# A change to a kernel

A Trainium2 kernel in raw Bass. Each change is traced through the code before it is run; then its result is given, and at the end why.

## The inputs

From the reference program:

~~~python
D_MODEL = 2048
BATCH = 1
SEQ = 256
DEPTH = 1
DEC_BATCH = 8
DEC_SEQ = 8
PAST_LEN = 256
PAGE_SIZE = 128
MIX_W = D_MODEL
NSA_W = MIX_W // 2
POOL_W = MIX_W - NSA_W
HEAD_DIM = 64
N_HEADS = NSA_W // HEAD_DIM
N_KV = 4
GROUP = N_HEADS // N_KV
KV_W = N_KV * HEAD_DIM
CMP_BLOCK = 32
CMP_STRIDE = 16
SEL_BLOCK = 64
SEL_TOP = 16
WINDOW = 512
Q_BLOCK = 64
POOL_SIZES = (2, 4, 8, 16)
N_POOL = len(POOL_SIZES)
POOL_GW = POOL_W // N_POOL
POOL_BUF = max(POOL_SIZES) - 1
PEER_HEADS = 8
PEER_QDIM = 256
N_KEYS = 128
N_EXPERTS = N_KEYS * N_KEYS
PEER_TOPK = 16
PEER_TBLOCK = 128
IN_COLS = NSA_W + 3 * 2 * KV_W + 3 * N_HEADS + POOL_W
EPS = 1e-6
NEG = -1e30
FORCE_BONUS = 1e4
kernel_name = 'hymba_nsa_pool_peer_step'
~~~

The reference program's inputs, by name, type and shape:

~~~text
x_prompt: float32 [1, 256, 2048]
x_sample: float32 [8, 8, 2048]
cache_kv_cmp: float32 [20, 128, 2, 4, 64]
cache_kv_slc: float32 [20, 128, 2, 4, 64]
cache_kv_win: float32 [8, 256, 2, 4, 64]
state_pool: float32 [8, 15, 1024]
page_table: int32 [8, 2]
c_prompt: float32 [1, 2048]
c_sample: float32 [8, 2048]
w_ada: float32 [2048, 12288]
b_ada: float32 [12288]
g_norm1: float32 [2048]
g_norm2: float32 [2048]
w_in: float32 [2048, 3632]
w_out: float32 [2048, 2048]
g_qnorm: float32 [64]
g_knorm: float32 [3, 64]
cmp_pe: float32 [2, 32, 4, 64]
w_cmp: float32 [2, 4, 32, 64, 64]
w_pool: float32 [4, 256, 256]
pool_scale: float32 [1024]
peer_wq: float32 [2048, 2048]
peer_subkeys: float32 [2, 8, 128, 128]
peer_u: float32 [16384, 2048]
peer_v: float32 [16384, 2048]
~~~

## The kernel

This version passes the check below. Parts that the changes do not touch are left out, as marked.

~~~python
import numpy as np
import concourse.bass as bass
from concourse import mybir
from contextlib import ExitStack
F32 = mybir.dt.float32
I32 = mybir.dt.int32
U32 = mybir.dt.uint32
ALU = mybir.AluOpType
ACT = mybir.ActivationFunctionType
X_AXIS = mybir.AxisListType.X
D = 2048
NK = D // 128
TP = 256
DB, DT = 8, 8
TS = DB * DT
TOK = TP + TS
TILES = 3
# ... lines 18 to 22 left out
POOL_W = D - NSA_W
# ... lines 24 to 33 left out
COL_U = COL_GL + 3 * NH
PH, PK, TOPK = 8, 128, 16
HP = 2 * PH
HH = PH // 2
EPS = 1e-6
SC_QK = HD ** -0.5
MASKED = -1e30
SLOT = 2096
N_PHYS = (DB * (PAST // PAGE) * 5) // 4
WORDS = 53208
# ... lines 44 to 50 stand in the diff
def constants():
    c = np.zeros((128, C_N), np.float32)
    p = np.arange(128)
    c[p, C_ID + p] = 1.0
    c[:, C_BLK:C_BLK + 128] = (p[:, None] // 64 == p[None, :] // 64) / 64.0
    for j in range(4):
        for b in range(DB):
            c[32 * j + b, C_SELF + b] = c[32 * j + b, C_SELF + DB + b] = 1.0
        c[32 * j + DB, C_SELF + 2 * DB] = 1.0
        c[32 * j + DB, C_SELT:C_SELT + 128] = 1.0
# ... lines 61 to 83 left out
    s_row, t_row = slopes[rows // DT], rows % DT
    bs = np.full((128, DB, PAST + TS), MASKED, np.float64)
    bcs = np.full((128, DB, NS_C), MASKED, np.float64)
    for b in range(DB):
        bs[:, b, :PAST] = -inv * s_row[:, None] * (PAST + t_row[:, None] - np.arange(PAST)[None])
        dn = t_row[:, None] - np.arange(DT)[None]
        bs[:, b, PAST + b * DT:PAST + (b + 1) * DT] = np.where(dn >= 0, -inv * s_row[:, None] * dn, MASKED)
        bcs[:, b, b * NC_:(b + 1) * NC_] = -inv * s_row[:, None] * (PAST + t_row[:, None] - pos_c[None])
    pool = np.zeros((128, 4, 3 * 128 + 128), np.float32)
    for i, w in enumerate(POOL_SIZES):
        for t in range(TP):
            cnt = min(w, t + 1)
            for s in range(max(0, t - w + 1), t + 1):
# ... lines 97 to 99 left out
                elif s < 128:
# ... lines 101 to 115 left out
def build(nc, I, O, scratch):
    ctx = ExitStack()
    with ctx:
        arena = ctx.enter_context(nc.sbuf_tensor("arena", [128, WORDS], F32))
        PS = ctx.enter_context(nc.psum_tensor("PS", [128, 8, 512], F32))
        parked = nc.dram_tensor("parked_rows", (128, D), F32).ap()
        def sem(name):
            return ctx.enter_context(nc.semaphore(name))
        def view(at, *dims):
            n = int(np.prod(dims))
            v = arena[:, at:at + n]
            if len(dims) == 1:
                return v
            names = "abcde"[:len(dims)]
            return v.rearrange(f"p ({' '.join(names)}) -> p {' '.join(names)}",
                               **{k: d for k, d in zip(names[1:], dims[1:])})
        R_H2, R_W, R_Z2, R_H = 6 * SLOT, 7 * SLOT, 11 * SLOT, 12 * SLOT
# ... lines 133 to 139 left out
        ident, blk = cst[:, C_ID:C_ID + 128], cst[:, C_BLK:C_BLK + 128]
# ... lines 141 to 152 left out
        eid = view(early_at, TILES, PH, TOPK).bitcast(I32)
        gw = view(early_at + 384, TILES, PH, TOPK)
        dots = view(early_at + 768, TILES, 128)
        eid_s = eid[:, 2].rearrange("p a b -> p (a b)")[:, 0:64]
# ... lines 157 to 170 left out
        mod = keep(6, SECTION)
        mod_at = at[0] - 6 * SECTION
# ... lines 173 to 177 left out
        sq_junk = view(R_H + 2048, D)
        X = view(R_X, TILES, D)
        CT = view(R_X, 8, DB, 128)
        CTp = view(R_CT, 8, (TP + CMP_BLOCK) // 2)
        cin = view(39616, D)
# ... lines 183 to 188 left out
        WC = [view(R_W, NKV, CMP_BLOCK // 2, HD), view(R_W + 4096, NKV, CMP_BLOCK // 2, HD)]
        cpage = view(R_W + 8192, 4, 512)
# ... lines 191 to 195 left out
        poolB0, DTt0, g2b = view(R_A + 3584, 4, 144), view(R_A + 4160, 8, 128), view(R_A + 5184, SECTION)
# ... lines 197 to 199 left out
        biasP0, WP0 = view(R_W, NH, 128), view(R_W + 2048, 4, 2, POOL_GW)
        GB_0, X1_0 = view(R_W + 4096, D), view(R_W + 6144, D)
        H2_0 = view(R_H2, D)
        H2T_0, QPT_0 = view(R_A, NK, 128), view(R_A + 2048, NK, 128)
        Z1, Z2 = view(R_A, IN_COLS), view(R_Z2, IN_COLS)
# ... lines 205 to 208 left out
        poolB12, past_u = view(R_W, 4, 256), view(R_W + 1024, POOL_W)
        WP12, DTt12 = view(R_W + 2048, 4, 2, POOL_GW), view(R_W + 4096, 8, 192)
        biasP, Pp, PTp = view(R_S, NH, 256), view(R_W, 2, 2, 512), view(R_W + 5632, 2, 1280)
        biasS, biasCS = view(R_W + 5632, DB, PAST + TS), view(R_S + 4096, DB, NS_C)
        kpage = [view(R_A + 1024 * i, 2, 2, KVW) for i in range(3)]
        vpage = [view(R_W + 1024 * i, 2, 2, KVW) for i in range(2)]
        KTb, Ps, PTs = view(R_Z2, 2, 2, 2, 256), view(R_Z2 + 2048, 2, 760), view(R_W + 2048, 2, 7 * 128)
        X1_12 = view(R_A, 2, D)
        GB_12 = [view(R_Z2, 2, 2 * SECTION), view(R_S + 4096, 2, 2 * SECTION)]
        X1_0b = view(R_S + 4096, D)
        H2_12 = view(26688, 2, D)
        H2T_12 = view(R_Z2, NK, 192)
        QPT_12 = view(R_W, HP, 256)
        GB2 = view(R_S, 2, D)
# ... lines 223 to 229 stand in the diff
        def h2(t):
            return H2_0 if t == 0 else H2_12[:, t - 1]
        def scratch_of(group):
            if group == 0:
                sc, k = view(R_S, 1, HP, PK), R_S + 2048
            else:
                sc, k = view(R_W + 4096, 2, HP, PK), R_W + 8192
            cand, onehot, k = k, k + 1024, k + 2048
            return dict(sc=sc, cand=view(cand, HH, TOPK, TOPK), onehot=view(onehot, HH, TOPK, TOPK),
# ... lines 239 to 242 left out
        N_SLOT = 8 + 4 + 3 + 1
# ... lines 244 to 281 left out
        s_parkx, s_backx = sem("x1_parked"), sem("x1_back")
        s_ob = sem("out_tile0_bank")
        s_gp, s_gb, s_x1 = sem("gate1_psum"), sem("gate1"), sem("x1_ready")
        s_sq2, s_ms2, s_rt2 = sem("squares2"), sem("mean_sq2"), sem("root2")
        s_g2in, s_m2, s_h2 = sem("g_norm2_in"), sem("mod2_psum"), sem("h2_ready")
        s_ht, s_htA = sem("h2_T_psum"), sem("h2_T")
        s_g2p, s_g2 = sem("gate2_psum"), sem("gate2")
        s_qA = sem("peer_q")
        s_skp, s_skc = sem("subkeys_T_psum"), sem("subkeys_T")
# ... lines 291 to 297 stand in the diff
        s_dotp, N_DOTP = s_scp, 4 + N_SCORES
        s_dotx, N_DOTX = s_x1, 4 + 2
        s_stage, s_dots, s_gelu = sem("dots_staged"), sem("dots_ready"), sem("gelu_ready")
        s_diag, s_prow = sem("row_weights_spread"), sem("row_used_by_pe")
        s_facc, s_fold, s_y = sem("acc_ready"), sem("folded"), sem("y_ready")
        s_yst = [sem("y_tile0_stored"), sem("y_stored")]
        dve_chain = sem("dve_chain")
        n_link = [0]
        def link(ins):
# ... lines 307 to 309 left out
        def wait(eng, s, n):
            if n > 0:
                eng.wait_ge(s, n)
# ... lines 313 to 332 left out
        index = {p: i for i, p in enumerate(pieces)}
        slot_at = [k * SLOT for k in range(7)] + [R_Z2] + [R_W + k * SLOT for k in range(4)] + [R_S, R_S + 2048, R_S + 4096] + [R_H]
# ... lines 335 to 346 left out
        count, arrived, former, last_in = [0] * (N_SLOT - 4), [], [], [-1] * N_SLOT
        for i, p in enumerate(pieces):
# ... lines 349 to 352 left out
            former.append(last_in[k])
# ... lines 354 to 356 left out
        def used(eng, *piece):
            eng.wait_ge(s_free, index[piece] + 1)
# ... lines 359 to 363 left out
        def load_piece(eng, i):
            kind, n, c = (*pieces[i], 0)[:3]
            dst, done = slot(i), s_piece[slot_number(i)]
            wait(eng, s_free, former[i] + 1)
            if kind == "ada":
                eng.dma_start(dst[:, 0:D], I["w_ada"][rows_of(c), n * D:(n + 1) * D]).then_inc(done, 16)
            elif kind == "ia":
                eng.dma_start(dst[:, 0:W_A], I["w_in"][rows_of(n), 0:W_A]).then_inc(done, 16)
            elif kind == "ib":
                eng.dma_start(dst[:, 0:W_B], I["w_in"][rows_of(n), W_A:IN_COLS]).then_inc(done, 16)
            elif kind == "wq":
                eng.dma_start(dst[:, 0:D], I["peer_wq"][rows_of(n), :]).then_inc(done, 16)
            elif kind == "wq0":
                quad = dst[:, 0:D].rearrange("p (c n) -> p c n", c=4)
                eng.dma_start(quad, wq_rows[:, 4 * c:4 * c + 4, n * SECTION:(n + 1) * SECTION]).then_inc(done, 16)
            elif kind == "out" and n >= 8:
                eng.dma_start(dst[:, 0:D], I["w_out"][rows_of(n), :]).then_inc(done, 16)
            elif kind == "out":
                for gi in range(2):
                    eng.dma_start(dst[64 * gi:64 * gi + 64, 0:D], w_out_nsa[n // 4, gi, :, n % 4, :]).then_inc(done, 16)
            else:
                cols = slice(n * D // 2, (n + 1) * D // 2)
                pair = dst[:, 0:D].rearrange("p (c n) -> p c n", c=2)
                eng.dma_start(pair, w_out_rows[:, 2 * c:2 * c + 2, cols]).then_inc(done, 16)
# ... lines 388 to 393 left out
        GROUPS = [[0], [1, 2]]
        N_PARTS, FIRST_PART, N_HEADS = [4, 4, 1], [0, 4, 8], [PH, PH, HH]
        PHASES = [("u", 0), ("v", 0), ("u", 1), ("v", 1), ("u", 2), ("v", 2)]
        NROWS = [128, 128, 64]
        BASE = [sum(NROWS[t] for _, t in PHASES[:i]) for i in range(len(PHASES))]
        PE_ROWS = [BASE[3] + n for n in range(3, 120, 4)]
        PE_SUMS = [BASE[5] + n for n in range(3, 60, 4)]
        PE_DOTS = [BASE[2] + n for n in range(9, 126, 6)]
        def by_pe(k):
# ... lines 403 to 409 stand in the diff
            return v.rearrange("p (gi r d) -> p gi r d", gi=2, r=4)
        def bias_rows(eng, k):
            for j in range(4):
                eng.dma_start(mod[32 * j + DB + 1:32 * j + DB + 2, k, :], I["b_ada"][k * D + j * SECTION:k * D + (j + 1) * SECTION].rearrange("(a n) -> a n", a=1)).then_inc(s_bada[0 if k == 2 else 1 if k < 5 else 2], 16)
        block = ctx.enter_context(nc.Block())
        @block.sync
        def _(sp):
            wc = I["w_cmp"].rearrange("c g (l a) d e -> c (a d) (g l) e", a=2)
            cmp_rows = I["cache_kv_cmp"].rearrange("n s c g d -> (n s) (c g d)")
            def cmp_weights(c):
                sp.dma_start(WC[c].rearrange("p g l e -> p (g l) e"), wc[c]).then_inc(s_wc[c], 16)
            def cmp_pages(m0):
                for m in range(m0, m0 + 4):
                    wait(sp, s_ct, m - 3)
                    page = sp.value_load(pgi[0:1, m:m + 1], min_val=0, max_val=N_PHYS - 1)
                    sp.dma_start(cpage[:, m % 4, :], cmp_rows[bass.ds(page * PAGE, PAGE), :]).then_inc(s_cpage[m % 4], 16)
# ... lines 426 to 456 left out
            sp.wait_ge(s_eid, N_PARTS[0])
# ... lines 458 to 485 left out
            def cached(b, c, dst, done):
                for j in range(2):
                    page = sp.value_load(pgi[0:1, 2 * b + j:2 * b + j + 1], min_val=0, max_val=N_PHYS - 1)
                    sp.dma_start(dst[:, 0, j, :], slc_rows[bass.ds(page * PAGE, PAGE), c, :]).then_inc(done, 16)
# ... lines 490 to 513 left out
            for t in range(2):
                sp.wait_ge(s_y, t + 1)
                sp.dma_start(O["y_prompt"][0, t * 128:(t + 1) * 128, :], acc[t]).then_inc(s_yst[min(t, 1)], 16)
            for i in range(4):
                cols = slice(i * SECTION, (i + 1) * SECTION)
                sp.wait_ge(s_y, 2 + i + 1)
                sp.dma_start(O["y_sample"].rearrange("b t d -> (b t) d")[:, cols], acc[2][0:TS, cols]).then_inc(s_yst[1], 16)
# ... lines 521 to 526 left out
        def _(pool):
            pool.dma_start(pgi, I["page_table"].rearrange("(a b) j -> a (b j)", a=1).to_broadcast([128, 16])).then_inc(s_pt_in, 16)
            pool.dma_start(g1_raw[0:NK, :], I["g_norm1"].rearrange("(c p) -> c p", p=128)).then_inc(s_gain, 16)
            pool.dma_start(b1_raw[0:2 * NK, :], I["b_ada"][0:2 * D].rearrange("(c p) -> c p", p=128)).then_inc(s_gain, 16)
# ... lines 531 to 540 left out
            for j in range(4):
                pool.dma_start(g2b[32 * j:32 * j + 32, :], I["g_norm2"][j * SECTION:(j + 1) * SECTION].rearrange("(a d) -> a d", a=1).to_broadcast([32, SECTION])).then_inc(s_g2in, 16)
# ... lines 543 to 557 left out
            pool.wait_ge(s_norm, 1)
            for name, col in (("slc_prompt", COL_S), ("win_prompt", COL_W)):
                pool.dma_start(O[name][0, 0:128].rearrange("s c g d -> s (c g d)"), Z0[:, col:col + 512]).then_inc(s_zout0, 16)
            pool.wait_ge(s_adaC, 5)
            bias_rows(pool, 4)
            pool.wait_ge(s_h2, 4)
            pool.dma_start(parked, X1_0).then_inc(s_parkx, 16)
            pool.dma_start(O["win_sample"][:, 0:PAST - DT].rearrange("b s c g d -> b (s c g d)"),
                           I["cache_kv_win"][:, DT:PAST].rearrange("b s c g d -> b (s c g d)")).then_inc(s_out, 16)
# ... lines 567 to 599 stand in the diff
            A = nc.scalar.activation
            def chunk_out(k):
                used(act, "ada", k, NK - 1)
                A(mod[:, k, :], PS[:, 6 if k in (0, 5) else 7, :], copy).then_inc(s_adaC, 1)
            act.wait_ge(s_cps, 1)
            A(sigT, PS[:, 0, 0:NK * 9], exp, scale=-1.0).then_inc(s_sig, 1)
            act.wait_ge(s_x, 48)
            for t in range(TILES):
                wait(act, s_sq, t)
# ... lines 609 to 662 left out
            for i, (k, bank) in enumerate(((3, 0), (3, 1), (2, 6))):
# ... lines 664 to 678 left out
            for u in range(8):
# ... lines 680 to 686 left out
                if u == 0:
                    act.wait_ge(s_gp, 4)
                    for n in range(4):
                        A(GB_0[:, n * SECTION:(n + 1) * SECTION], PS[:, n, :], copy).then_inc(s_gb, 1)
            def norm2(group):
                tiles = GROUPS[group]
                if group == 0:
                    for n in range(4):
                        cols = slice(n * SECTION, (n + 1) * SECTION)
# ... lines 696 to 714 left out
            def expert_exp(t):
                for part in range(N_PARTS[t]):
                    n = N_HEADS[t] // N_PARTS[t]
                    w = gw[:, t, part * n:(part + 1) * n]
                    act.wait_ge(s_e2, FIRST_PART[t] + part + 1)
                    A(w, w, exp).then_inc(s_e2x, 1)
            def gelu(t):
                act.wait_ge(s_dots, t + 1)
                A(dots[:, t, 0:NROWS[t]], dots[:, t, 0:NROWS[t]], ACT.Gelu).then_inc(s_gelu, 1)
# ... lines 724 to 732 left out
            for i, col in enumerate((COL_S, COL_W)):
# ... lines 734 to 803 left out
            def s_exps(b):
                act.wait_ge(q_mx, b + 1)
                for k, (lo, hi) in enumerate(SPANS):
                    v = Ps[:, b % 2, lo:hi]
                    A(v, v, exp, bias=nm[:, b % 2, k:k + 1], scale=SC_QK, accum_out=sm[:, b % 2, k:k + 1]).then_inc(q_exp, 1)
            def s_scale(b):
                act.wait_ge(s_pg, N_PG + 8 + b + 1)
                for k, (lo, hi) in enumerate(SPANS):
# ... lines 812 to 830 left out
            for h in range(2):
                act.wait_ge(s_gp, 5 + h)
                for k in range(2):
                    for m in range(2):
                        A(GB_12[h][:, k, m * SECTION:(m + 1) * SECTION], PS[:, 4 + 2 * k + m, :], copy).then_inc(s_gb, 1)
# ... lines 836 to 848 left out
            for i in range(8):
                act.wait_ge(s_g2p, i + 1)
                A(GB2[:, i // 4, (i % 4) * SECTION:(i % 4 + 1) * SECTION], PS[:, i, :], copy).then_inc(s_g2, 1)
            act.wait_ge(s_ht, N_ROWT)
            for i in range(4):
                A(H2T_1[:, 4 * i:4 * i + 4, :], PS[:, i, :].rearrange("p (a b) -> p a b", a=4), copy).then_inc(s_htA, 1)
            for j in range(len(PE_DOTS)):
                wait(act, s_dotp, N_DOTP + j if j else 0)
                for i in range(4):
                    act.wait_ge(s_rowT, N_ROWT + 4 * j + i + 1)
# ... lines 859 to 864 left out
        def _(pe):
            mm, turn = nc.tensor.matmul, nc.tensor.transpose
            def need(*piece):
                i = index[piece]
                pe.wait_ge(s_piece[slot_number(i)], arrived[i])
                return slot(i)
            def ada(k, a, b):
                for c in range(a, b):
                    w = need("ada", k, c)
                    for j in range(4):
                        last = mm(PS[32 * j:32 * j + 32, 6 if k in (0, 5) else 7, :], cT[:, c, :], w[:, j * SECTION:(j + 1) * SECTION],
# ... lines 876 to 880 left out
            def turn_pairs(bank, at, src, n):
                for k in range(8):
                    for a in range(2):
                        last = mm(PS[64 * a:64 * a + 64, bank, at + k * n // 2:at + (k + 1) * n // 2], src[:, k * 64:(k + 1) * 64], ident[0:n, a:n:2],
# ... lines 885 to 887 left out
            for c in range(NK):
                last = turn(PS[:, 0, c * 9:c * 9 + 9], cin[0:9, c * 128:(c + 1) * 128], ident[0:9, 0:9])
# ... lines 890 to 893 left out
            turn(PS[:, 1, 0:NK], g1_raw[0:NK, :], ident[0:NK, 0:NK])
            turn(PS[:, 1, 24:24 + 2 * NK], b1_raw[0:2 * NK, :], ident[0:2 * NK, 0:2 * NK])
            turn(PS[:, 1, 16:24], ps_raw[0:8, :], ident[0:8, 0:8])
            turn_pairs(1, 128, pe_raw[0:CMP_BLOCK], CMP_BLOCK).then_inc(s_gT, 1)
            for i in range(HP):
                last = turn(PS[:, 2 + i // 4, (i % 4) * 128:(i % 4 + 1) * 128], sk_raw[:, i, :], ident)
# ... lines 900 to 904 left out
            for c in range(NK):
                wait(pe, s_hD if c % 2 else s_hA, c // 2)
                for t in range(TILES):
                    n = 128 if t < 2 else TS
                    last = turn(PS[:, c % 2, t * 128:t * 128 + n], X[0:n, t, c * 128:(c + 1) * 128], ident[0:n, 0:n])
# ... lines 910 to 1002 left out
            for gp in range(2):
                turn(PS[0:NS_C, 3, gp * 128:(gp + 1) * 128], VCT[:, gp, 0:NS_C], ident)
            for gp in range(2):
                last = turn(PS[0:NC_, 3, 256 + gp * 128:256 + (gp + 1) * 128], VCT[:, gp, NS_C:NS_C + NC_], ident)
# ... lines 1007 to 1009 left out
            def turn_q(t, banks):
                n = 128 if t < 2 else TS
                for gp in range(2):
                    for r in range(4):
                        last = turn(PS[:, banks[gp], r * 128:r * 128 + n], Z[t][0:n, gp * 512 + r * 128:gp * 512 + (r + 1) * 128], ident[0:n, 0:n])
                return last
            def turn_k(t, bank):
                n = 128 if t < 2 else TS
                for br, col in enumerate((COL_S, COL_W)):
                    for gp in range(2):
                        k = 2 * br + gp
                        last = turn(PS[:, bank, k * 128:k * 128 + n], Z[t][0:n, col + gp * 128:col + (gp + 1) * 128], ident[0:n, 0:n])
# ... lines 1022 to 1059 left out
            for i, (n, bank) in enumerate(((3, 0), (3, 1), (2, 6))):
# ... lines 1061 to 1088 left out
            for u in range(8):
# ... lines 1090 to 1092 left out
                for gi in range(2):
                    for k in range(2):
                        turn(PS[:, 6, gi * 256 + k * 128:gi * 256 + (k + 1) * 128], Pp0[:, u % 2, gi, k * 128:(k + 1) * 128], ident)
                    last = turn(PS[0:NC_, 7, gi * 128:(gi + 1) * 128], PC[:, gi, gp * 4 + r, :], ident)
# ... lines 1097 to 1134 left out
            for i in range(4):
                pe.wait_ge(s_h2, i + 1)
                for c in range(4 * i, 4 * i + 4):
                    last = turn(PS[:, 4 + i, (c % 4) * 128:(c % 4 + 1) * 128], H2_0[:, c * 128:(c + 1) * 128], ident)
# ... lines 1139 to 1149 left out
            for q in range(4):
                for k in range(4):
                    w = need("wq0", q, k)[:, 0:D].rearrange("p (c n) -> p c n", c=4)
# ... lines 1153 to 1173 left out
            for c in range(NK):
                w = need("ib", c, 1)
                x1_, x2_ = hT12[:, c, 0:128], hT12[:, c, 128:192]
                for n, o in enumerate((0, 512, U_B, U_B + 512)):
# ... lines 1178 to 1180 left out
                for n, o in enumerate((0, 512, U_B, U_B + 512)):
# ... lines 1182 to 1226 left out
            for u in range(8, 16):
# ... lines 1228 to 1230 left out
                for gi in range(2):
                    for k in range(4):
                        turn(PS[:, 4 + gi, k * 128:(k + 1) * 128], Pp[:, u % 2, gi, k * 128:(k + 1) * 128], ident)
                    last = turn(PS[0:NC_, 6, gi * 128:(gi + 1) * 128], PC[:, gi, gp * 4 + r, :], ident)
# ... lines 1235 to 1247 left out
            def s_keys(b):
                pe.wait_ge(s_kpage[b % 3], N_CPAGE + 48 * (b // 3 + 1))
                wait(pe, s_ktA, 2 * b)
                for br in range(2):
                    for gp in range(2):
                        for j in range(2):
                            last = turn(PS[:, 4 + br, gp * 256 + j * 128:gp * 256 + (j + 1) * 128], kpage[b % 3][:, br, j, gp * 128:(gp + 1) * 128], ident)
# ... lines 1255 to 1270 left out
            for b in range(DB):
# ... lines 1272 to 1278 left out
                for k, at_ in enumerate((0, 128, 320, 448)):
                    turn(PS[:, 6, k * 128:(k + 1) * 128], P[:, at_:at_ + 128], ident)
                for k, at_ in enumerate((256, 576)):
                    turn(PS[0:TS, 7, k * 128:(k + 1) * 128], P[:, at_:at_ + TS], ident)
                turn(PS[0:NS_C, 7, 256:384], P[:, 640:760], ident).then_inc(q_T, 1)
# ... lines 1284 to 1296 left out
            for h in range(2):
# ... lines 1298 to 1303 left out
                for cc in range(NK // 2):
                    w = need("out1", h, cc)[:, 0:D].rearrange("p (c n) -> p c n", c=2)
# ... lines 1306 to 1312 left out
            for n in range(4):
                pe.wait_ge(s_x1, 6)
                wait(pe, s_h2, 4 + n - 1)
                for m, chunk in enumerate((4, 3)):
# ... lines 1317 to 1320 left out
            for c in range(NK):
                wait(pe, s_htA, 4 + c - 7 if c >= 8 else 0)
                for k in range(2):
                    n = 128 if k == 0 else TS
                    last = turn(PS[:, c % 8, k * 128:k * 128 + n], H2_12[0:n, k, c * 128:(c + 1) * 128], ident[0:n, 0:n])
# ... lines 1326 to 1346 left out
                last.then_inc(s_scp, 1)
            pe.wait_ge(s_sc, 4 + 6)
            ada(5, 0, NK)
            pe.wait_ge(s_adaC, 6)
            pe.wait_ge(s_bada[2], 64)
            for i in range(8):
                spread(i, 5, i % 4, selT[:, i // 4, :]).then_inc(s_g2p, 1)
            pe.wait_ge(s_g2, 8)
            for c in range(NK):
# ... lines 1356 to 1366 stand in the diff
                    if c % 4 == 0:
                        pe.wait_ge(s_rowTA, N_ROWTA + 4 * j + c // 4 + 1)
                    last = mm(PS[:, 4 + j % 2, 0:128], rowT[:, c, :], H2T_1[:, c, :], start=(c == 0), stop=(c == NK - 1))
                last.then_inc(s_dotp, 1)
# ... lines 1371 to 1388 stand in the diff
                mm(PS[0:TS, i, :], fold, acc[2][:, i * SECTION:(i + 1) * SECTION], start=False, stop=True).then_inc(s_fold, 1)
        @block.vector
        def _(dve):
            V = nc.vector
            V.memset(zeros, 0.0)
            V.memset(cT, 0.0).then_inc(s_stage, 1)
            dve.wait_ge(s_sig, 1)
            link(V.tensor_scalar(sigT, sigT, 1.0, None, ALU.add))
            link(V.reciprocal(sigT, sigT))
# ... lines 1398 to 1400 left out
            V.tensor_scalar(sumsq[:, 0:3], sumsq[:, 0:3], 1.0 / D, EPS, ALU.mult, ALU.add).then_inc(s_ms, 1)
# ... lines 1402 to 1424 left out
            for k, to in enumerate((B1T, A1T)):
                for j in range(4):
                    cs = slice(4 * j, 4 * j + 4)
                    last = V.tensor_tensor(to[:, cs], PS[:, 2 + j, 68 * k:68 * k + 68].rearrange("p (a b) -> p a b", b=17), b1[:, k, cs].unsqueeze(2).to_broadcast([128, 4, 17]), ALU.add)
            link(last)
            V.scalar_tensor_tensor(out=A1T, in0=A1T, scalar=1.0, in1=g1T.unsqueeze(2).to_broadcast([128, NK, 17]), op0=ALU.add, op1=ALU.mult).then_inc(s_m1c, 1)
# ... lines 1431 to 1433 left out
            for c in range(NK):
                p = hT12[:, c, 0:128]
                V.tensor_scalar(p, p, A1T[:, c, 16:17], B1T[:, c, 16:17], ALU.mult, ALU.add).then_inc(s_hD, 1)
            for c in range(NK):
# ... lines 1438 to 1440 left out
                last = V.tensor_tensor(o, o, B_, ALU.add)
# ... lines 1442 to 1448 left out
            def squares(t, k, sq_z):
# ... lines 1450 to 1452 left out
                return V.tensor_reduce(r, sq, X_AXIS, ALU.add)
            def mean_sq(q):
                return V.tensor_scalar(q, q, 1.0 / HD, EPS, ALU.mult, ALU.add)
# ... lines 1456 to 1469 left out
            for c, to in ((0, KC), (1, VCT)):
                dve.wait_ge(s_cmpp, c + 1)
                for gp in range(2):
                    pe_col = PS[:, 2 + c, gp * 150 + NC_ + 1:gp * 150 + NC_ + 2]
                    V.tensor_scalar(to[:, gp, 0:NS_C], to[:, gp, 0:NS_C], pe_col, None, ALU.add)
                    last = V.tensor_scalar(to[:, gp, NS_C:NS_C + NC_], PS[:, 2 + c, gp * 150:gp * 150 + NC_], pe_col, None, ALU.add)
# ... lines 1476 to 1482 left out
            V.tensor_scalar(kc_sq, PS[:, 2, 0:270], EPS, None, ALU.add).then_inc(s_kc2, 1)
# ... lines 1484 to 1506 left out
            link(V.tensor_scalar(GK[:, 0, :], GK[:, 0, :], 1.0, None, ALU.add))
# ... lines 1508 to 1510 left out
            def cmp_shift(t, bank):
                dve.wait_ge(s_csc, t + 1)
                dve.wait_ge(s_plin1 if t else s_bp0, 16 * 7 if t else 32)
                for gi in range(2):
                    last = V.tensor_tensor(PC[:, gi], PS[:, bank + gi, 0:8 * NC_].rearrange("p (a b) -> p a b", a=8), biasC[:, gi], ALU.add)
# ... lines 1516 to 1518 left out
            def cmp_norm(t):
                dve.wait_ge(s_cex, t + 1)
                link(V.tensor_reduce(cmax, PCf, X_AXIS, ALU.add))
# ... lines 1522 to 1528 left out
            def p_max(u):
# ... lines 1530 to 1535 left out
                for gi in range(2):
                    h = (2 * gp + gi) * GROUP + r
                    for br in range(2):
# ... lines 1539 to 1543 left out
                        last = V.tensor_tensor_reduce(out=out, in0=src, in1=bias, scale=1.0, scalar=-3.0e38, op0=ALU.add, op1=ALU.max, accum_out=mxv[:, u % 2, k:k + 1])
# ... lines 1545 to 1566 left out
            for u in range(8):
# ... lines 1568 to 1570 left out
                if u == 6:
                    dve.wait_ge(s_bada[1], 128)
                    dve.wait_ge(s_g2in, 64)
                    V.scalar_tensor_tensor(out=mod[:, 4, :], in0=mod[:, 4, :], scalar=cst[:, C_ROW9:C_ROW9 + 1], in1=g2b, op0=ALU.add, op1=ALU.mult).then_inc(s_a2, 1)
            def add1(h):
# ... lines 1576 to 1579 left out
                for k in range(2):
                    for m in range(2):
                        p = PS[:, 4 * h + 2 * k + m, :]
                        last = V.tensor_tensor(p, p, GB_12[h][:, k, m * SECTION:(m + 1) * SECTION], ALU.mult)
                link(last)
                yield
                for k in range(2):
                    for m in range(2):
                        v = X1_12[:, k, (2 * h + m) * SECTION:(2 * h + m + 1) * SECTION]
                        last = V.tensor_tensor(v, v, PS[:, 4 * h + 2 * k + m, :], ALU.add)
                last.then_inc(s_x1, 1)
                dve.wait_ge(s_x1, 4 + h + 1)
            def rms2(group):
                lo, hi = GROUPS[group][0], GROUPS[group][-1] + 1
                dve.wait_ge(s_sq2, 4 if group == 0 else 6)
                V.tensor_scalar(sumsq[:, lo:hi], sumsq[:, lo:hi], 1.0 / D, EPS, ALU.mult, ALU.add).then_inc(s_ms2, 1)
                dve.wait_ge(s_rt2, group + 1)
                link(V.reciprocal(rstd[:, lo:hi], rstd[:, lo:hi]))
            def modulate2(n):
                cols = slice(n * SECTION, (n + 1) * SECTION)
# ... lines 1600 to 1605 left out
                for k in range(2):
                    last = V.tensor_tensor(H2_12[:, k, cols], H2_12[:, k, cols], bank(1, k), ALU.add)
# ... lines 1608 to 1626 left out
            def experts(t, part):
                group = 0 if t == 0 else 1
                n = N_HEADS[t] // N_PARTS[t]
                heads = slice(part * n, (part + 1) * n)
                b = scratch_of(group)
                sc = b["sc"][:, GROUPS[group].index(t)]
                cand, onehot, val2, idx2 = [b[name][:, 0:n] for name in ("cand", "onehot", "val2", "idx2")]
                val1, idx1, idx1f = [b[name][:, 0:2 * n] for name in ("val1", "idx1", "idx1f")]
                ab_i, ab_f, picked = [b[name][:, :, 0:n] for name in ("ab_i", "ab_f", "picked")]
                if group == 0:
                    dve.wait_ge(s_sc, part + 1)
                else:
                    dve.wait_ge(s_sc, 4 + part + 1 if t == 1 else 4 + 6)
                yield from top16([sc[:, 2 * n * part + i, :] for i in range(2 * n)], val1, idx1, 2 * n)
                link(V.tensor_copy(idx1f, idx1))
                v1 = val1.rearrange("p (h two) k -> p h two k", two=2)
                i1 = idx1f.rearrange("p (h two) k -> p h two k", two=2)
                shape = [128, n, TOPK, TOPK]
                link(V.tensor_tensor(cand, v1[:, :, 0, :].unsqueeze(3).to_broadcast(shape), v1[:, :, 1, :].unsqueeze(2).to_broadcast(shape), ALU.add))
                yield
                yield from top16([cand[:, h].rearrange("p a b -> p (a b)") for h in range(n)], val2, idx2, n)
                V.tensor_scalar(ab_i[:, 0], idx2, 4, None, ALU.logical_shift_right)
                link(V.tensor_scalar(ab_i[:, 1], idx2, 15, None, ALU.bitwise_and))
                link(V.tensor_copy(ab_f, ab_i))
                V.tensor_tensor(gw[:, t, heads], val2, val2[:, :, 0:1].to_broadcast([128, n, TOPK]), ALU.subtract).then_inc(s_e2, 1)
                for key in range(2):
                    link(V.tensor_tensor(onehot, iota.unsqueeze(1).unsqueeze(1).to_broadcast(shape), ab_f[:, key].unsqueeze(3).to_broadcast(shape), ALU.is_equal))
                    yield
                    link(V.tensor_tensor(onehot, onehot, i1[:, :, key, :].unsqueeze(2).to_broadcast(shape), ALU.mult))
                    yield
                    link(V.tensor_reduce(picked[:, key], onehot, X_AXIS, ALU.add))
                    yield
                link(V.scalar_tensor_tensor(out=eid[:, t, heads], in0=picked[:, 0], scalar=float(PK), in1=picked[:, 1], op0=ALU.mult, op1=ALU.add))
                dve.sem_inc(s_eid, 1)
            def shares(t):
                n = N_HEADS[t]
                w, total = gw[:, t, 0:n], stat[:, 16:16 + n]
                dve.wait_ge(s_e2x, FIRST_PART[t] + N_PARTS[t])
                link(V.tensor_reduce(total, w, X_AXIS, ALU.add))
                link(V.reciprocal(total, total))
                link(V.tensor_tensor(w, w, total.unsqueeze(2).to_broadcast([128, n, TOPK]), ALU.mult))
            for n in range(4):
                dve.wait_ge(s_ob, n + 1)
                p = PS[:, n, :]
                link(V.tensor_tensor(p, p, GB_0[:, n * SECTION:(n + 1) * SECTION], ALU.mult))
                v = X1_0[:, n * SECTION:(n + 1) * SECTION]
                V.tensor_tensor(v, v, p, ALU.add).then_inc(s_x1, 1)
            dve.wait_ge(s_x1, 4)
            dve.wait_ge(s_sq2, 4)
            link(V.tensor_reduce(sumsq[:, 0:1], bank_sq, X_AXIS, ALU.add))
            rms2(0)
            dve.wait_ge(s_m2, 1)
            for n in range(4):
                cols = slice(n * SECTION, (n + 1) * SECTION)
                link(V.scalar_tensor_tensor(out=H2_0[:, cols], in0=X1_0[:, cols], scalar=rstd[:, 0:1], in1=PS[:, 4 + n, :], op0=ALU.mult, op1=ALU.mult))
                V.tensor_tensor(H2_0[:, cols], H2_0[:, cols], PS[:, n, :], ALU.add).then_inc(s_h2, 1)
            for part in range(2):
                for _ in experts(0, part):
                    pass
            def pause(n):
                for _ in range(n):
                    yield
            def paced(work, n):
                for _ in work:
                    yield from pause(n)
            def s_max(b):
# ... lines 1693 to 1696 left out
                for k, (lo, hi) in enumerate(SPANS):
                    last = V.tensor_tensor_reduce(out=Ps[:, b % 2, lo:hi], in0=src[k], in1=bias[k], scale=1.0, scalar=-3.0e38, op0=ALU.add, op1=ALU.max, accum_out=mxv[:, b % 2, k:k + 1])
                link(last)
                V.tensor_scalar(nm[:, b % 2, 0:3], mxv[:, b % 2, 0:3], -SC_QK, None, ALU.mult).then_inc(q_mx, 1)
            def smp_norm(b):
                dve.wait_ge(q_exp, 3 * b + 3)
                link(V.reciprocal(sm[:, b % 2, 0:3], sm[:, b % 2, 0:3]))
                for k, x in enumerate((1, 2, 0)):
                    last = V.tensor_tensor(sm[:, b % 2, k:k + 1], sm[:, b % 2, k:k + 1], gates_s[:, b, x:x + 1], ALU.mult)
                last.then_inc(s_pg, 1)
            def beside_dots():
                for part in (2, 3):
                    yield from experts(0, part)
                yield from pause(Q_PAUSE)
# ... lines 1711 to 1716 left out
                yield from pause(2)
# ... lines 1718 to 1724 left out
                yield from pause(K_PAUSE)
# ... lines 1726 to 1744 left out
                V.tensor_scalar(GK[:, 1, :], GK[:, 1, :], 1.0, None, ALU.add)
                link(V.tensor_scalar(GK[0:TS, 2, :], GK[0:TS, 2, :], 1.0, None, ALU.add))
                V.reciprocal(GK[:, 1, :], GK[:, 1, :])
                V.reciprocal(GK[0:TS, 2, :], GK[0:TS, 2, :]).then_inc(s_gk, 1)
                yield from pause(4)
                cmp_shift(1, 6)
                yield from pause(2)
                for c in range(8):
                    dve.wait_ge(s_dt, 3 + c + 1)
                    V.tensor_tensor(DTt12[:, c, 0:16], PS[:, 3 + c % 3, 0:16], DX[:, c, :], ALU.add).then_inc(s_dx, 1)
                    if c % 2 == 1:
                        yield
                yield from pause(3)
                cmp_norm(1)
                yield from pause(4)
# ... lines 1760 to 1768 left out
            def beside_sums():
                yield from pause(S_PAUSE)
# ... lines 1771 to 1773 left out
                for b in range(DB):
                    yield from pause(2)
                    smp_norm(b)
                    if b + 1 < DB:
                        yield from pause(2)
                        s_max(b + 1)
                    yield from pause(2)
                for h in range(2):
                    yield from pause(OUT_PAUSE[h])
                    yield from add1(h)
# ... lines 1784 to 1786 left out
                V.tensor_scalar(sumsq[:, 1:3], sumsq[:, 1:3], 1.0 / D, EPS, ALU.mult, ALU.add).then_inc(s_ms2, 1)
                yield
                dve.wait_ge(s_rt2, 2)
                link(V.reciprocal(rstd[:, 1:3], rstd[:, 1:3]))
                for n in range(4):
                    modulate2(n)
                    if n == 1:
                        yield
                        yield
                yield from pause(WQ_PAUSE)
                for part in range(2):
                    yield from experts(1, part)
            def beside_dots1():
                for part in (2, 3):
                    yield from paced(experts(1, part), 2)
            def beside_sums1():
                yield
                dve.wait_ge(s_g2, 8)
                dve.wait_ge(s_backx, 16)
                finish(0)
                yield
                yield from paced(experts(2, 0), 2)
                yield from pause(2)
                shares(2)
            def weights(t):
                n = NROWS[t]
                dve.wait_ge(s_gelu, t + 1)
                g = gw[:, t].rearrange("p a b -> p (a b)") if t < 2 else gw_s
                link(V.tensor_tensor(dots[:, t, 0:n], dots[:, t, 0:n], g, ALU.mult))
            def finish(t):
                link(V.tensor_tensor(acc[t], acc[t], GB2[:, 0, :], ALU.mult))
                V.tensor_tensor(acc[t], acc[t], X1_0b if t == 0 else x1(t), ALU.add).then_inc(s_y, 1)
            def dot_rows(t, k0, beside):
                def extract(j):
                    col = PE_DOTS[j] - k0
                    dve.wait_ge(s_dotp, N_DOTP + j + 1)
                    wait(dve, s_dotx, N_DOTX + j if j else 0)
                    V.tensor_tensor_reduce(out=diag[:, 0, :], in0=PS[:, 4 + j % 2, 0:128], in1=ident, scale=1.0, scalar=0.0, op0=ALU.mult, op1=ALU.add,
                                           accum_out=dots[:, t, col:col + 1]).then_inc(s_dotx, 1)
                done = 0
                for r in range(128):
                    k = k0 + r
                    if k - 10 in PE_DOTS:
                        extract(done)
                        done += 1
# ... lines 1832 to 1839 stand in the diff
                    pass
                while t == 1 and done < len(PE_DOTS):
                    extract(done)
                    done += 1
                if t == 1:
                    dve.wait_ge(s_dotx, N_DOTX + len(PE_DOTS))
                dve.wait_ge(s_rowfree, by_dve(k0 + 127))
                dve.sem_inc(s_dots, 1)
            dot_rows(0, 0, beside_dots())
            shares(0)
            weights(0)
            def sum_rows(t, k0, beside):
                for r in range(128):
                    k = k0 + r
                    if k + 2 in PE_ROWS:
                        j = PE_ROWS.index(k + 2)
                        wait(dve, s_prow, j - 1)
                        V.tensor_scalar(diag[:, j % 2, :], ident, dots[:, t, r + 2:r + 3], None, ALU.mult).then_inc(s_diag, 1)
# ... lines 1858 to 1868 stand in the diff
                    pass
            sum_rows(0, 128, beside_sums())
            dot_rows(1, 256, beside_dots1())
            shares(1)
            weights(1)
            sum_rows(1, 384, beside_sums1())
            dve.wait_ge(s_prow, len(PE_ROWS))
# ... lines 1876 to 1888 stand in the diff
                k = BASE[5] + r
                if k + 2 in PE_SUMS:
                    j = PE_SUMS.index(k + 2)
                    dve.wait_ge(s_prow, len(PE_ROWS) + j - 1)
# ... lines 1893 to 1899 stand in the diff
                elif r < TS - 1:
                    V.scalar_tensor_tensor(out=acc[2], in0=buf, scalar=w, in1=acc[2], op0=ALU.mult, op1=ALU.add).then_inc(s_rowfree, 1)
                else:
                    for i in range(4):
                        cols = slice(i * SECTION, (i + 1) * SECTION)
                        V.scalar_tensor_tensor(out=acc[2][:, cols], in0=buf[:, cols], scalar=w, in1=acc[2][:, cols], op0=ALU.mult, op1=ALU.add).then_inc(s_facc, 1)
                if r < TS - 1:
                    dve.wait_ge(s_rowfree, by_dve(k))
            for i in range(4):
                dve.wait_ge(s_fold, i + 1)
                cols = slice(i * SECTION, (i + 1) * SECTION)
                link(V.tensor_tensor(acc[2][0:TS, cols], PS[0:TS, i, :], GB2[0:TS, 1, cols], ALU.mult))
                V.tensor_tensor(acc[2][0:TS, cols], acc[2][0:TS, cols], x1(2)[0:TS, cols], ALU.add).then_inc(s_y, 1)
# ... lines 1913 to 1915 left out
_OUTS = [("y_prompt", (1, TP, D)), ("y_sample", (DB, DT, D)),
         ("cmp_prompt", (1, TP, 2, NKV, HD)), ("slc_prompt", (1, TP, 2, NKV, HD)), ("win_prompt", (1, TP, 2, NKV, HD)), ("pool_prompt", (1, POOL_BUF, POOL_W)),
         ("cmp_sample", (DB, DT, 2, NKV, HD)), ("slc_sample", (DB, DT, 2, NKV, HD)), ("win_sample", (DB, PAST, 2, NKV, HD)), ("pool_sample", (DB, POOL_BUF, POOL_W))]
def kernel(**inputs):
    import concourse.bacc as bacc
    from concourse.bass_utils import run_bass_kernel_spmd
    nc = bacc.Bacc("TRN2", target_bir_lowering=False, num_devices=1)
    arrays, ins, outs = {}, {}, {}
    for name, a in [(n, np.ascontiguousarray(inputs[n])) for n in _INS] + list(constants().items()):
        arrays[f"in_{name}"] = a
        ins[name] = nc.dram_tensor(f"in_{name}", a.shape, mybir.dt.from_np(a.dtype), kind="ExternalInput").ap()
    for name, shape in _OUTS:
        outs[name] = nc.dram_tensor(f"out_{name}", shape, F32, kind="ExternalOutput").ap()
# ... lines 1929 to 1932 left out
~~~

## The check

Each version is built for the chip and then run in the instruction-level simulator with its race detector on. The run must end, and the outputs must be finite and agree with the reference within bounds. A version can fail by a data race, a semaphore race, a deadlock, NaN or inf, wrong values, a read of memory that it has not written, or a refusal by the build. The simulator fills memory that was never written with NaN and refuses most reads of bytes that still belong to an earlier tile. The race detector takes semaphore waits and drains, with what follows from them, as order. Queue order serves between TensorE's matmuls and transposes, except in the row-tile case below; on another engine it does not order a compute instruction's write after an earlier compute instruction's read, whatever the distance. It also counts as data races, when nothing orders them, two engines on one PSUM bank and 32-partition quadrant, reads included; two matmuls from different row tiles of one tiling mode into one bank and quadrant; and two Pool instructions in which different Q7 cores both read or both write the same 16 partitions, the cores being counted from each operand's start partition. A wait on an engine's compute instruction covers its earlier compute instructions. Most reads of SBUF or PSUM bytes last written under another tensor's name are refused, padding included.

## Change 1, to the kernel above

~~~diff
--- before.py
+++ after.py
@@ -44,7 +44,7 @@
 NROW = 6
 N_SCORES = 6
 Q_PAUSE, K_PAUSE, S_PAUSE, OUT_PAUSE, WQ_PAUSE = 12, 20, 3, (21, 13), 44
-LAST_BASE = 4 * 128
+RING_BASE = 256 + 64
 SECTION = 512
 C_ID, C_BLK, C_SELF, C_SELT, C_FOLD, C_IOTA, C_VALID, C_ROW9 = 0, 128, 256, 280, 536, 600, 616, 618
 C_N = 620
@@ -223,7 +223,7 @@
         rows_ring = view(0, NROW, D)
         diag = view(42440, 2, 128)
         H2T_1, rowT = view(R_W, NK, 128), view(R_W + 2048, NK, 128)
-        last_row = [view(R_W + 4096, D), view(R_W + 6144, D)] + [rows_ring[:, (LAST_BASE + i) % NROW, :] for i in range(NROW)]
+        last_row = [view(R_Z2, D), view(R_W + 4096, D)] + [rows_ring[:, (RING_BASE + i) % NROW, :] for i in range(NROW)]
         acc = [H2_0, view(R_W, D), H2_0]
         def x1(t):
             return X1_0 if t == 0 else X1_12[:, t - 1]
@@ -291,7 +291,7 @@
         s_scp, s_sc = sem("peer_scores_psum"), sem("peer_scores")
         s_e2, s_e2x, s_eid = sem("expert_logits"), sem("expert_exp"), sem("experts_ready")
         s_row = [sem(f"row_in{i}") for i in range(NROW)]
-        s_lrow = [sem(f"loop_row_in{i}") for i in range(2)] + [s_row[(LAST_BASE + i) % NROW] for i in range(NROW)]
+        s_lrow = [sem(f"loop_row_in{i}") for i in range(2)] + [s_row[(RING_BASE + i) % NROW] for i in range(NROW)]
         s_rowfree = sem("row_used")
         s_rowT, N_ROWT = s_ht, 4 + NK + 1
         s_rowTA, N_ROWTA = s_htA, 4 + NK + 4
@@ -403,7 +403,17 @@
             return len([n for n in PE_DOTS + PE_ROWS + PE_SUMS if n <= k])
         def by_dve(k):
             return k + 1 - by_pe(k)
-        before = [0, 0] + [16 * len(range((LAST_BASE + i) % NROW, LAST_BASE, NROW)) for i in range(NROW)]
+        before = [0, 0] + [16 * len(range((RING_BASE + i) % NROW, RING_BASE, NROW)) for i in range(NROW)]
+        def home(k):
+            return rows_ring[:, k % NROW, :] if k < RING_BASE else last_row[(k - RING_BASE) % 8]
+        def landed(eng, k):
+            n = k - RING_BASE
+            if n < 0:
+                eng.wait_ge(s_row[k % NROW], 16 * (k // NROW + 1))
+            else:
+                eng.wait_ge(s_lrow[n % 8], before[n % 8] + 16 * (n // 8 + 1))
+        def gathered(k):
+            return s_row[k % NROW] if k < RING_BASE else s_lrow[(k - RING_BASE) % 8]
         def by_head(v):
             return v.rearrange("p (r gi d) -> p gi r d", r=4, gi=2)
         def of_bank(v):
@@ -567,33 +577,24 @@
             pool.dma_start(O["pool_sample"][:, 0:POOL_BUF - DT, :], I["state_pool"][:, DT:POOL_BUF, :]).then_inc(s_out, 16)
             tables = {"u": I["peer_u"], "v": I["peer_v"]}
             used(pool, "wq0", 1, 1)
-            for ph, (kind, t) in enumerate(PHASES[:4]):
+            for ph, (kind, t) in enumerate(PHASES):
                 ids = eid[:, t].rearrange("p a b -> p (a b)")
                 for r in range(NROWS[t]):
                     k = BASE[ph] + r
                     n = NROWS[t] // N_PARTS[t]
                     if kind == "u" and r % n == 0:
                         pool.wait_ge(s_eid, FIRST_PART[t] + r // n + 1)
-                    if k - NROW in PE_DOTS:
-                        pool.wait_ge(s_rowT, N_ROWT + 4 * (PE_DOTS.index(k - NROW) + 1))
-                    elif k - NROW in PE_ROWS:
-                        pool.wait_ge(s_prow, PE_ROWS.index(k - NROW) + 1)
-                    elif k >= NROW:
-                        pool.wait_ge(s_rowfree, by_dve(k - NROW))
-                    pool.indirect_dma_start(out=rows_ring[:, k % NROW, :], out_offset=None, in_=tables[kind],
-                                            in_offset=bass.IndirectOffsetOnAxis(ap=ids[:, r:r + 1], axis=0)).then_inc(s_row[k % NROW], 16)
-            ids = eid[:, 2].rearrange("p a b -> p (a b)")
-            pool.wait_ge(s_eid, FIRST_PART[2] + 1)
-            for n in range(2 * TS):
-                former = LAST_BASE + n - 8
-                if former in PE_ROWS:
-                    pool.wait_ge(s_prow, PE_ROWS.index(former) + 1)
-                elif former in PE_SUMS:
-                    pool.wait_ge(s_prow, len(PE_ROWS) + PE_SUMS.index(former) + 1)
-                else:
-                    pool.wait_ge(s_rowfree, by_dve(former))
-                pool.indirect_dma_start(out=last_row[n % 8], out_offset=None, in_=tables["uv"[n // TS]],
-                                        in_offset=bass.IndirectOffsetOnAxis(ap=ids[:, n % TS:n % TS + 1], axis=0)).then_inc(s_lrow[n % 8], 16)
+                    if k == RING_BASE:
+                        pool.wait_ge(s_eid, FIRST_PART[2])
+                    former = k - NROW if k < RING_BASE else k - 8
+                    if former in PE_DOTS:
+                        pool.wait_ge(s_rowT, N_ROWT + 4 * (PE_DOTS.index(former) + 1))
+                    elif former in PE_ROWS + PE_SUMS:
+                        pool.wait_ge(s_prow, (PE_ROWS + PE_SUMS).index(former) + 1)
+                    elif former >= 0:
+                        pool.wait_ge(s_rowfree, by_dve(former))
+                    pool.indirect_dma_start(out=home(k), out_offset=None, in_=tables[kind],
+                                            in_offset=bass.IndirectOffsetOnAxis(ap=ids[:, r:r + 1], axis=0)).then_inc(gathered(k), 16)
         @block.scalar
         def _(act):
             copy, exp, sqrt = ACT.Copy, ACT.Exp, ACT.Sqrt
@@ -1356,11 +1357,11 @@
                 last = turn(PS[:, c // 4, (c % 4) * 128:(c % 4 + 1) * 128], H2_12[:, 0, c * 128:(c + 1) * 128], ident)
             last.then_inc(s_ht, 1)
             for j, k in enumerate(PE_DOTS):
-                pe.wait_ge(s_row[k % NROW], 16 * (k // NROW + 1))
+                landed(pe, k)
                 for i in range(4):
                     pe.wait_ge(s_rowTA, N_ROWTA + 4 * j - 4 + i + 1)
                     for c in range(4 * i, 4 * i + 4):
-                        last = turn(PS[:, i, (c % 4) * 128:(c % 4 + 1) * 128], rows_ring[:, k % NROW, c * 128:(c + 1) * 128], ident)
+                        last = turn(PS[:, i, (c % 4) * 128:(c % 4 + 1) * 128], home(k)[:, c * 128:(c + 1) * 128], ident)
                     last.then_inc(s_rowT, 1)
                 wait(pe, s_dotx, N_DOTX + j - 1 if j > 1 else 0)
                 for c in range(NK):
@@ -1371,18 +1372,17 @@
             pe.wait_ge(s_rowTA, N_ROWTA + 4 * len(PE_DOTS))
             for j, k in enumerate(PE_ROWS):
                 pe.wait_ge(s_diag, j + 1)
-                pe.wait_ge(s_row[k % NROW], 16 * (k // NROW + 1))
+                landed(pe, k)
                 for n in range(4):
-                    last = mm(PS[:, n, :], diag[:, j % 2, :], rows_ring[:, k % NROW, n * SECTION:(n + 1) * SECTION],
+                    last = mm(PS[:, n, :], diag[:, j % 2, :], home(k)[:, n * SECTION:(n + 1) * SECTION],
                               start=(j == 0), stop=(j == len(PE_ROWS) - 1))
                 last.then_inc(s_prow, 1)
             pe.wait_ge(s_facc, 1)
             for j, k in enumerate(PE_SUMS):
-                n = k - LAST_BASE
                 pe.wait_ge(s_diag, len(PE_ROWS) + j + 1)
-                pe.wait_ge(s_lrow[n % 8], before[n % 8] + 16 * (n // 8 + 1))
+                landed(pe, k)
                 for i in range(4):
-                    last = mm(PS[0:TS, i, :], diag[:, j % 2, 0:TS], last_row[n % 8][:, i * SECTION:(i + 1) * SECTION], start=(j == 0), stop=False)
+                    last = mm(PS[0:TS, i, :], diag[:, j % 2, 0:TS], home(k)[:, i * SECTION:(i + 1) * SECTION], start=(j == 0), stop=False)
                 last.then_inc(s_prow, 1)
             for i in range(4):
                 pe.wait_ge(s_facc, 1 + i + 1)
@@ -1832,8 +1832,8 @@
                     if k in PE_DOTS:
                         next(beside, None)
                         continue
-                    dve.wait_ge(s_row[k % NROW], 16 * (k // NROW + 1))
-                    buf = rows_ring[:, k % NROW, :]
+                    landed(dve, k)
+                    buf = home(k)
                     V.tensor_tensor_reduce(out=buf, in0=buf, in1=h2(t), scale=1.0, scalar=0.0, op0=ALU.mult, op1=ALU.add, accum_out=dots[:, t, r:r + 1]).then_inc(s_rowfree, 1)
                     next(beside, None)
                 for _ in beside:
@@ -1858,11 +1858,11 @@
                     if k in PE_ROWS:
                         next(beside, None)
                         continue
-                    dve.wait_ge(s_row[k % NROW], 16 * (k // NROW + 1))
+                    landed(dve, k)
                     if r == 0:
-                        V.tensor_scalar(acc[t], rows_ring[:, k % NROW, :], dots[:, t, 0:1], None, ALU.mult).then_inc(s_rowfree, 1)
+                        V.tensor_scalar(acc[t], home(k), dots[:, t, 0:1], None, ALU.mult).then_inc(s_rowfree, 1)
                     else:
-                        V.scalar_tensor_tensor(out=acc[t], in0=rows_ring[:, k % NROW, :], scalar=dots[:, t, r:r + 1], in1=acc[t], op0=ALU.mult, op1=ALU.add).then_inc(s_rowfree, 1)
+                        V.scalar_tensor_tensor(out=acc[t], in0=home(k), scalar=dots[:, t, r:r + 1], in1=acc[t], op0=ALU.mult, op1=ALU.add).then_inc(s_rowfree, 1)
                     dve.wait_ge(s_rowfree, by_dve(k))
                     next(beside, None)
                 for _ in beside:
@@ -1876,13 +1876,11 @@
             link(V.tensor_tensor(acc[1], acc[1], PS[:, 0:4, :].rearrange("p a b -> p (a b)"), ALU.add))
             dve.sem_inc(s_facc, 1)
             finish(1)
-            def last_landed(n):
-                dve.wait_ge(s_lrow[n % 8], before[n % 8] + 16 * (n // 8 + 1))
-                return last_row[n % 8]
             for r in range(TS):
-                buf = last_landed(r)
+                landed(dve, BASE[4] + r)
+                buf = home(BASE[4] + r)
                 V.tensor_tensor_reduce(out=buf, in0=buf, in1=h2(2), scale=1.0, scalar=0.0, op0=ALU.mult, op1=ALU.add, accum_out=dots[:, 2, r:r + 1]).then_inc(s_rowfree, 1)
-            dve.wait_ge(s_rowfree, by_dve(LAST_BASE + TS - 1))
+            dve.wait_ge(s_rowfree, by_dve(BASE[4] + TS - 1))
             dve.sem_inc(s_dots, 1)
             weights(2)
             for r in range(TS):
@@ -1893,7 +1891,8 @@
                     V.tensor_scalar(diag[:, j % 2, 0:TS], fold, dots[:, 2, r + 2:r + 3], None, ALU.mult).then_inc(s_diag, 1)
                 if k in PE_SUMS:
                     continue
-                buf, w = last_landed(TS + r), dots[:, 2, r:r + 1]
+                landed(dve, k)
+                buf, w = home(k), dots[:, 2, r:r + 1]
                 if r == 0:
                     dve.wait_ge(s_yst[0], 16)
                     V.tensor_scalar(acc[2], buf, w, None, ALU.mult).then_inc(s_rowfree, 1)
~~~

### Trace

1. The diff, in order.
- `LAST_BASE = 512` becomes `RING_BASE = 320`.
- `last_row[0]` and `[1]` move from `R_W+4096`, `R_W+6144` to `R_Z2`, `R_W+4096`; the six ring slots are rotated by 320.
- `s_lrow` and `before` are rebased on 320; `home`, `landed` and `gathered` are added.
- Pool: one gather loop over all six phases, a wait on `s_eid` ≥ `FIRST_PART[2]` at k = 320, and a former row of k-6 below 320, k-8 from it on.
- PE: the dot, row and sum readers use `landed`/`home`.
- DVE: `dot_rows`, `sum_rows` and the tile 2 loops use the same; `last_landed` goes.

2. Phases and addresses.
BASE is 0, 128, 256, 384, 512, 576. Rows 320 to 383 are the second half of phase u of tile 1, 384 to 511 are v of tile 1, and 512 to 639 are tile 2. The eight slots are therefore live from the middle of tile 1's dots.
`R_W` = 7*2096 = 14672 and `R_Z2` = 11*2096 = 23056. `last_row[0]` covers words 23056 to 25104 and `last_row[1]` covers 18768 to 20816.

3. Do the counts of `landed` meet the right gather?
320 % 6 = 2, so slot n=2 is ring slot 2. `before[2]` counts range(2, 320, 6), which is 2, 8, ..., 314: 53 gathers, 848. Row 322 then waits for 848+16 = 864 on `s_row[2]`, and its gather is the 54th. Row 320 waits for 16 on `loop_row_in0`. Middle trip, row 392: n=72, slot 0, 16*10 = 160, the tenth gather there. Last, row 639: n=319, slot 7, ring slot (320+5)%6 = 1, a multiple of 16 beyond `before[7]`. Each slot has its own semaphore with one gather in flight, since the next gather waits for the former's use. The counts hold.

4. Is the switch from six to eight slots safe on the ring slots?
Row 322 takes ring slot 2, whose last occupant was row 314, and former = 322-8 = 314. Row 327 takes ring slot 1, last used by 319, and former = 319. Rows 320 and 321 use new memory and wait for 312 and 313; 313 = 265+6*8 is in `PE_DOTS`, so the `s_rowT` branch is taken. `PE_ROWS + PE_SUMS` indexes straight through because `s_prow` counts the rows first, then the sums. Closed by `elif former >= 0: pool.wait_ge(s_rowfree, by_dve(former))` and its siblings.

5. Can the gate at row 320 stop the machine?
`pool.wait_ge(s_eid, FIRST_PART[2])` asks for 8, raised by `experts(1, 3)`, which DVE runs from `beside_dots1` one step per row, paced by two. DVE stops at `landed(dve, 320)`, so both parts must end within 64 steps; formerly part 3 was needed only by row 352, 96 steps. With Y yields per call, about 4Y steps are needed. Y holds one yield after `cand`, six in the key loop, and those of `top16` over four and two lists. The body of `top16` is left out. At one yield per list, Y is 13 and 52 steps suffice; at two, Y is 19 and 76 do not. This remains open and cannot be decided here.

6. What else lives in `last_row[1]`?
For group 1, `sc` is `view(R_W + 4096, 2, HP, PK)`: 4096 words, tile 1 at 18768 to 20816 and tile 2 at 20816 to 22864. `last_row[1]` is exactly tile 1's half. `experts(1, 3)` is its last reader, and the gate at 320 orders the gather after it; the previous linked operations end before `dve.sem_inc(s_eid, 1)`. Tile 2's scores stay untouched. `rowT` ends at 18768. This slot is clean.

7. What else lives in `last_row[0]`?
`scratch_of(1)` sets k = `R_W + 8192` = 22864, then `cand, onehot, k = k, k + 1024, k + 2048`. `cand` with HH=4 heads is 1024 words: 22864 to 23888. `onehot` is 23888 to 24912. The remaining small tensors start from 24912; their views are left out.
The new slot is 23056 to 25104. It covers 832 of `cand`'s words and all of `onehot`.
For tile 1 the gate at 320 closes this, since `experts(1, 3)` is over. Tile 2 uses the same group, `group = 0 if t == 0 else 1`, and `N_HEADS[2] // N_PARTS[2]` is 4, so all of `cand` and `onehot` are used.

8. When does `experts(2, 0)` run?
`sum_rows(1, 384, beside_sums1())` starts it two steps in, near row 386, as `paced(experts(2, 0), 2)`. Rows 384, 392, ..., 504 all arrive in `last_row[0]`. Does a wait keep them apart? The only gate on tile 2's part is `FIRST_PART[2] + r // n + 1` = 9, reached with k = 512. Rows 328 to 504 have none.
Take row 392: Pool waits for `s_rowfree` ≥ `by_dve(384)` and gathers into 23056 to 25104. DVE consumes 384, passes `dve.wait_ge(s_rowfree, by_dve(k))` and calls `next(beside, None)` on each row. DVE's next wait on that gather is `landed(dve, 392)`. A scratch write after row 384 has no order with it.
The same holds at every trip: a write after row 8m is consumed meets the gather of row 8m+8, allowed to go by that same consumption. A write after `landed` of 8m+8 but before its use would be ordered, yet `next(beside, None)` comes after the use. `PE_ROWS` are 387, 391, ..., all odd, so no row of this slot belongs to PE.

9. Could the pacing push the scratch writes past row 504, where the gate for 512 closes them?
The former kernel had to finish parts 2 and 3 in about 96 steps, or stall at row 352. That gives Y ≤ 24, hence at most about 17 yields for six lists. Eight lists then cost some 24 yields, if cost grows with the lists, or 48 rows: `cand` is written before about row 440. The `onehot` writes follow at two rows per yield. They fall well inside phase v of tile 1.

10. Do queue rules help?
The Trainium skill's DMA page gives the completion semaphore as the ordering a kernel author has; here DVE has not waited for the gather's semaphore before writing. The gather is a DMA issued from Pool and DVE is another engine. The bytes would also be damaged in value: rows of `peer_v` into `cand`, or scratch into a row that `acc[1]` sums. That comes after the race.

11. Remaining places.
Tile 2's loops: `BASE[4] + r` gives 512 to 575, `by_dve(575)` matches the old `LAST_BASE + TS - 1`, and k = `BASE[5] + r` is unchanged. The indirect gathers' operands keep their form and their destinations stay in SBUF.

12. Weighing.
The open question of step 5 would stop the run earlier, but rests on an unseen body, and the added gate points at an intended order. The overlap of `last_row[0]` with group 1's `cand` and `onehot` follows from printed addresses, and no wait covers rows 392 to 504. The forecast is a data race between the gathers into `R_Z2` and DVE's `experts(2, 0)`, with deadlock at row 320 as the alternative.

Verdict before the run: it fails with a data race (chance of passing: 5 in 100).

### Result

The version failed with a data race.

~~~text
RaceCondition: Single-core race (core 0)
WRITE(arena) without proper synchronization with prior op WRITE(arena) that updates loop_row_in0 to 160, but this WRITE only waited on loop_row_in0 >= 144. The prior op is SDMA packets on SWDGE queue 0 (qPoolDynamic) engines 0,1,2,3,4,5,6,7,8,9,10,11,12,13,14,15 (#434 on engine 0).
Prior Instruction I-3061 :  PL DMACopy out=[dt.float32@arena_set+23056:[[53208, 128], [1, 2048]]] in=[dt.float32@in_peer_v_set:[[2048, 16384], [1, 2048]], dt.int32@arena_set+44530:[[53208, 128], [1, 1]], R[Pool_last_index_3059]] queue=qPoolDynamic mode=Copy oob_is_err=True cce_op=AluOpType.bypass single_packet=False ant_dge_precooked=False  update:S[loop_row_in0]+=16
Current Instruction I-12412 : DVE Max wait:S[peer_scores]>=10 out=[dt.float32@arena_set+24912:[[53208, 128], [1, 8]]] in=[dt.float32@arena_set+20816:[[53208, 128], [1, 128]]] 
~~~

## Trying a fix

Steps 7 and 8 found it: row 392's gather raises `loop_row_in0` to 160 at word 23056, while DVE Max of `experts(2, 0)` writes scratch at 24912, having waited only for 144. The slot needs memory outside live scratch: `rowT`, free once tile 1's dots end.

~~~diff
--- before.py
+++ after.py
@@ -45,5 +45,5 @@
 N_SCORES = 6
 Q_PAUSE, K_PAUSE, S_PAUSE, OUT_PAUSE, WQ_PAUSE = 12, 20, 3, (21, 13), 44
-RING_BASE = 256 + 64
+RING_BASE = 256 + 128
 SECTION = 512
 C_ID, C_BLK, C_SELF, C_SELT, C_FOLD, C_IOTA, C_VALID, C_ROW9 = 0, 128, 256, 280, 536, 600, 616, 618
@@ -224,5 +224,5 @@
         diag = view(42440, 2, 128)
         H2T_1, rowT = view(R_W, NK, 128), view(R_W + 2048, NK, 128)
-        last_row = [view(R_Z2, D), view(R_W + 4096, D)] + [rows_ring[:, (RING_BASE + i) % NROW, :] for i in range(NROW)]
+        last_row = [view(R_W + 2048, D), view(R_W + 4096, D)] + [rows_ring[:, (RING_BASE + i) % NROW, :] for i in range(NROW)]
         acc = [H2_0, view(R_W, D), H2_0]
         def x1(t):
@@ -586,5 +586,5 @@
                         pool.wait_ge(s_eid, FIRST_PART[t] + r // n + 1)
                     if k == RING_BASE:
-                        pool.wait_ge(s_eid, FIRST_PART[2])
+                        pool.wait_ge(s_dotp, N_DOTP + len(PE_DOTS))
                     former = k - NROW if k < RING_BASE else k - 8
                     if former in PE_DOTS:
~~~

Words 16720 to 18768 lie below all of group 1's scores and scratch. The `s_dotp` wait puts row 384 after PE's last `rowT` read; row 352's wait for `s_eid` 8 already retires tile 1's scores. Ring slots still match k-8, and each `before` becomes 64*16. PE needs rows only to 379 and DVE to 383, so the gate cannot close a cycle. A left-out late use of `R_W + 2048` is the main risk. Eight slots still serve tile 1's sums. Chance of passing: 88 in 100.

The patched version passed the check.

The pass bears out the new home at 16720 to 18768, though not on a chip, and the patch cures the overlap. It gives up eight slots for rows 320 to 383, and Pool holds row 384 and all behind it until PE's last dot. "each `before` becomes 64*16" is false: the first two stay 0, only the six ring entries become 1024. No run tested the `s_dotp` wait alone.

## Why change 1 failed

The deciding rule comes from the Trainium skill's DMA page: work that must follow a gather has to wait for its completion semaphore. DVE had not waited for row 392's before it wrote the scratch, and Pool had not waited for tile 2's scratch to be done before it issued that gather. Before the change, both outer slots lay on group 1's scores, below `cand`, and `FIRST_PART[2] + 1` held their first gather until all nine parts were over.

A chip would be harmed (not run): either a row of `peer_v` or the top-16 values get overwritten.

The trace in hindsight. Steps 7 and 8 decided it, and they hold. The write that the message names is among the small tensors whose views step 7 marked as left out; `cand` and `onehot`, which step 12 blamed, overlap too and come later in the same call.

Step 5 rested on the unseen `top16`; the run issued row 392, so the gate at 320 opened and that hang did not occur. The patched version gates at 384 instead, on PE's dots, and its phase u of tile 1 needs the eighth part only by row 352, so it lacks that risk. Step 9's row estimate leaned on the same unseen body.

To carry over. When a change starts using a gather buffer earlier, list every scratch view that shares its words for all tiles still to be processed, and check that the gate before the first gather waits for the last of those users. Otherwise move the buffer to words that none of them still uses, or order each later user after the gather's completion and the last read of its row, and any next gather into the buffer after that user.
